# A change to a kernel

A Trainium2 kernel in Tile. Each change is traced through the code before it is run; then its result is given, and at the end why.

## The inputs

From the reference program:

~~~python
D_MODEL = 2048
BATCH = 1
SEQ = 256
DEPTH = 2
PLE_DIM = 256
N_EVEN = (DEPTH + 1) // 2
N_ODD = DEPTH // 2
CHUNK = 64
CONV_W = 4
EPS = 1e-6
A_DK = 128
A_WIDTH = D_MODEL // 2
A_HEADS = A_WIDTH // A_DK
A_DV = A_WIDTH // A_HEADS
A_QK = A_HEADS * A_DK
B_WIDTH = D_MODEL // 2
B_BLOCK = 128
B_BLOCKS = B_WIDTH // B_BLOCK
LRU_C = 8.0
C_DK = 128
C_DV = 256
C_WIDTH = D_MODEL
C_HEADS = C_WIDTH // C_DV
C_QK = C_HEADS * C_DK
EVEN_IN = 2 * A_QK + 2 * A_WIDTH + 2 * B_WIDTH
EVEN_MIX = A_WIDTH + B_WIDTH
ODD_IN = 2 * C_QK + 3 * C_WIDTH + 2 * C_HEADS
ODD_MIX = C_WIDTH
D_MIX = D_MODEL
SSD_INNER = D_MIX // 2
SSD_HEAD_DIM = 64
SSD_HEADS = SSD_INNER // SSD_HEAD_DIM
SSD_GROUPS = 2
SSD_HEADS_PER_GROUP = SSD_HEADS // SSD_GROUPS
SSD_STATE = 128
SSD_CONV = 4
SSD_CHUNK = 128
SSD_CONV_DIM = SSD_INNER + 2 * SSD_GROUPS * SSD_STATE
DT_MIN = 0.001
DT_MAX = 0.1
MLA_V_HEAD = 128
MLA_HEADS = (D_MIX - SSD_INNER) // MLA_V_HEAD
MLA_NOPE = 128
MLA_ROPE = 64
Q_BLOCK = 128
def setup_inputs(seed=0):
    out = dict(first_inputs(seed))
    for name, value in second_inputs(seed + 1).items():
        if name != "x":
            out[name + "_2"] = value
    return out
def setup_inputs(seed=0):
    import zlib
    import numpy as np
    out = dict(_drawn_inputs(seed))
    spreads = {}
    factors = {'e_norm': 3.027,
     'a_lb_logits': 7.955,
     'a_norm': 4.825,
     'b_b_r': 8.0,
     'b_b_i': 5.205,
     'o_norm': 3.657,
     'c_conv_b': 8.0,
     'c_b_i': 26.386,
     'c_norm': 7.61,
     'ple_norm': 2.953,
     'conv_b_2': 4.54,
     'd_skip_2': 4.789,
     'ssd_norm_g_2': 3.086,
     'q_a_norm_g_2': 8.0,
     'kv_a_norm_g_2': 8.0,
     'mla_q_norm_g_2': 8.0,
     'mla_k_norm_g_2': 8.0,
     'xattn_norm_g_2': 8.0,
     'mem_norm_g_2': 8.0,
     'xq_norm_g_2': 8.0,
     'xk_norm_g_2': 8.0,
     'ffn_norm_g_2': 3.09}
    for name, (base, spread) in spreads.items():
        noise = np.random.default_rng([zlib.crc32(name.encode()), seed]).standard_normal(out[name].shape)
        drawn = base * np.exp(spread * noise) if base else spread * noise
        out[name] = __import__('jax').numpy.asarray(drawn.astype(out[name].dtype))
    for name, factor in factors.items():
        out[name] = (out[name] * factor).astype(out[name].dtype)
    return out
~~~

## The kernel

This version passes the check below. Parts that the changes do not touch are left out, as marked.

~~~python
from contextlib import ExitStack
import numpy as np
import concourse.bass as bass
from concourse import mybir
F32 = mybir.dt.float32
F32R = mybir.dt.float32r
I32 = mybir.dt.int32
U8 = mybir.dt.uint8
AF = mybir.ActivationFunctionType
ALU = mybir.AluOpType
AX = mybir.AxisListType
PSUM = bass.MemoryType.PSUM
T = 256
# ... lines 14 to 20 left out
HGRN_LEVELS = (1, 2, 4, 8, 16, 32, 64)
# ... lines 22 to 27 left out
def _constants():
# ... lines 29 to 44 left out
    masks[:, len(HGRN_LEVELS) * 64:] = np.eye(128)
    return c, masks
def _body(tc, a, cst, msk, out, probe=None):
    nc = tc.nc
    V, S, G, PE = nc.vector, nc.scalar, nc.gpsimd, nc.tensor
    with ExitStack() as ctx:
# ... lines 51 to 59 stand in the diff
        tr_p = pool("tr", 2, space=PSUM)
# ... lines 61 to 68 stand in the diff
            p = one if name in ONCE else sm
            return p.tile(shape, F32, tag=name, name=name)
        def tr_tile(shape):
            return tr_p.tile(shape, F32, tag="tr", name="tr")
        def mx_tile(shape):
            return mx_p.tile(shape, F32, tag="mx", name="mx")
        mm = PE.matmul
# ... lines 76 to 110 left out
        def vc(key, i=0):
            j = col[key] + i
            return vcols[:, j:j + 1]
        with tc.high_priority(offset=1000000):
# ... lines 115 to 118 left out
                first_loads(c)
# ... lines 120 to 182 stand in the diff
            if gain is None:
                S.activation(hi, src, AF.Copy)
                V.tensor_tensor(lo, src, hi.bitcast(F32), ALU.subtract)
            else:
                S.activation(hi, src, AF.Copy, scale=gain)
                V.scalar_tensor_tensor(lo, src, gain, hi.bitcast(F32), ALU.mult, ALU.subtract)
        def to_features(src, gain=None):
            hi, lo = new_pair()
            with hp():
                for b in range(2):
# ... lines 193 to 196 left out
                    if gain is None:
                        split(hi[:, 2 * b:2 * b + 2, :], lo[:, 2 * b:2 * b + 2, :], ps)
                    else:
                        for j in range(2):
                            split(hi[:, 2 * b + j, :], lo[:, 2 * b + j, :], ps[:, j, :], gain(b * 2 + j))
# ... lines 202 to 208 stand in the diff
                n *= s
            S.activation(junk[:, :n], src, AF.Square, accum_out=dst)
# ... lines 211 to 214 left out
        def flat(ap):
            return ap.rearrange("p a b -> p (a b)")
# ... lines 217 to 231 left out
        def res_add(ps, c):
            with hp():
                for m in range(2):
                    hs = h[:, m, c * 512:(c + 1) * 512]
                    V.tensor_tensor(hs, ps[m], hs, ALU.add)
        def res_sumsq(ss, c):
# ... lines 238 to 244 stand in the diff
            return u
        def log1p(dst, z, shape):
            s = small(shape, "lg_s")
            s2 = small(shape, "lg_s2")
            p = small(shape, "lg_p")
# ... lines 250 to 270 left out
        def conv_taps(x, bias, tap, ntile, rows_per_tap, t0, dst):
            for q in range(ntile):
                V.tensor_scalar(
                    dst[:, q, :], x[:, q, :], vc(tap, 3 * rows_per_tap + t0 + q), vc(bias, t0 + q), ALU.mult, ALU.add
                )
                for d in (1, 2, 3):
                    V.scalar_tensor_tensor(
                        dst[:, q, d:], x[:, q, :T - d], vc(tap, (3 - d) * rows_per_tap + t0 + q),
                        dst[:, q, d:], ALU.mult, ALU.add,
                    )
# ... lines 281 to 290 stand in the diff
                    PE.transpose(ps[:, j, m * 128:(m + 1) * 128], pt[:, m, j * 128:(j + 1) * 128], ident)
            split(hl[:, 0], hl[:, 1], ps)
            ss = small([128, 2, 4], "pss")
# ... lines 294 to 300 stand in the diff
                    sumsq(ss[:, m, c:c + 1], u[:, m, :])
                pl.append(u)
            r = row_scale(ss, D)
            for c in range(4):
                for m in range(2):
                    V.scalar_tensor_tensor(
                        pl[c][:, m, :], pl[c][:, m, :], r[:, m:m + 1],
                        gb[c // 2][:, (c % 2) * 512:(c % 2 + 1) * 512], ALU.mult, ALU.mult,
                    )
            return pl
        def ple_gate(i, pairs, pl, after):
            for c in range(4):
                ps = tokens_by_cols(reader(pairs), K16, a["ple_gate_w"][i], c * 512, 512)
                with hp():
                    for m in range(2):
                        sg = wtile([128, 512], "sg")
                        S.activation(sg, ps[m], AF.Sigmoid)
                        V.tensor_tensor(sg, sg, pl[c][:, m, :], ALU.mult)
                        hs = h[:, m, c * 512:(c + 1) * 512]
# ... lines 320 to 332 left out
        xp = []
# ... lines 334 to 338 left out
        xt = reader(xp)
        w_in = a["e_w_in"][0]
        load_cols(16, [
            ("lb", rows("a_lb_logits")), ("bcw", rows("b_conv_w", 0)),
            ("bcb", rows("b_conv_b")), ("bbr", rows("b_b_r")), ("bbi", rows("b_b_i")),
# ... lines 344 to 350 stand in the diff
        oml = one.tile([128, 8], F32, name="oml")
        sp4 = one.tile([128, 8], F32, name="sp4")
# ... lines 353 to 357 left out
        V.tensor_tensor(le[:, 0, :], l0, lmx, ALU.subtract)
# ... lines 359 to 367 left out
        V.tensor_scalar(sp4, sp4, 4.0, None, ALU.mult)
# ... lines 369 to 375 stand in the diff
            k = evac_rbc(ps, rbc, "k")
            pf = sg
            S.activation(pf, k, AF.Sigmoid)
            S.activation(k, k, AF.Sigmoid, scale=-1.0)
            for j in range(4):
                i = hf * 4 + j
# ... lines 382 to 395 stand in the diff
            G.memset(pb, 0.0)
            for n, m in enumerate(HGRN_LEVELS + (128,)):
                def halves(u):
                    return flat(u).rearrange("p (b two m) -> p b two m", two=2, m=m)
                qd = wtile([128, 512], "qd")
                V.tensor_tensor(
                    qd.rearrange("p (b m) -> p b m", m=m), halves(q)[:, :, 1, :], halves(pf)[:, :, 1, :], ALU.mult
                )
# ... lines 404 to 413 stand in the diff
                    with hp():
                        for j in range(4):
                            for st in range(2):
                                mm(
                                    sc[:, j, st, :], kd[:, j, st * 128:(st + 1) * 128],
# ... lines 419 to 437 left out
                else:
                    sc = mx_tile([128, 4, 128])
                    with hp():
                        for j in range(4):
                            mm(sc[:, j, :], kd[:, j, 0:128], qd[:, j * 128:(j + 1) * 128], start=True, stop=True)
                    S.copy(pa[:, :, 128:256], sc)
            eye = mk[:, len(HGRN_LEVELS) * 64:].unsqueeze(1).to_broadcast([128, 4, 128])
            for st in range(2):
                sc = mx_tile([128, 4, 128])
                with hp():
                    for j in range(4):
# ... lines 449 to 455 stand in the diff
                with hp():
                    for j in range(4):
                        vs = slice(j * 128, (j + 1) * 128)
                        if m == 0:
                            mm(o[:, j, :], pa[:, j, 0:128], v[:, 0, vs], start=True, stop=True)
                        else:
                            mm(o[:, j, :], pa[:, j, 128:256], v[:, 0, vs], start=True, stop=False)
                            mm(o[:, j, :], pb[:, j, :], v[:, 1, vs], start=False, stop=True)
                S.copy(y[:, m, :], flat(o))
# ... lines 465 to 467 left out
            rsqrt(flat(rs), flat(ss), 8, 1.0 / 128)
# ... lines 469 to 475 stand in the diff
                    V.scalar_tensor_tensor(g[:, m, :], ps[m], r[:, m:m + 1], g[:, m, :], ALU.mult, ALU.mult)
            for m in range(2):
                for j in range(4):
                    s = slice(j * 128, (j + 1) * 128)
                    V.scalar_tensor_tensor(y[:, m, s], y[:, m, s], rs[:, m, j:j + 1], g[:, m, s], ALU.mult, ALU.mult)
            return to_features(
                lambda m, j: y[:, m, j * 128:(j + 1) * 128], lambda j: vc("a_norm", hf * 4 + j)
            )
# ... lines 484 to 496 stand in the diff
                    with hp():
                        for j in range(2):
                            mm(gp[:, j, :], bw[:, g, b * 2 + j, :], xc[:, b * 2 + j, :], start=True, stop=True)
                    for j in range(2):
                        q = b * 2 + j
                        S.activation(dst[:, q, :], gp[:, j, :], AF.Sigmoid, bias=vc(bias, hf * 4 + q))
# ... lines 503 to 525 stand in the diff
            hi, lo = new_pair()
            split(hi, lo, z)
            return hi, lo
# ... lines 529 to 539 left out
        pl = ple(0)
        def mix_out(yp, ks, w, gain, ss=None, add_after=None):
            xp = []
# ... lines 543 to 553 left out
        xp = []
# ... lines 555 to 562 left out
        xt = reader(xp)
# ... lines 564 to 598 left out
        def lane_broadcast(src, i, n, dst):
            mm(dst, cc[0:n, C_IDENT + i:C_IDENT + i + 1].to_broadcast([n, 128]), src, start=True, stop=True)
        bcum = small([128, 2, 8], "bcum")
        gt = one.tile([128, 2, 8], F32, name="gt")
        cumsum_rows(bcum, lf, 8)
        V.tensor_tensor(gt, li, bcum, ALU.subtract)
# ... lines 605 to 611 stand in the diff
        with hp():
            for m in range(2):
                PE.transpose(ps[:, m, :], mlane[:8, m * 128:(m + 1) * 128], cc[:8, C_IDENT:C_IDENT + 8])
        V.tensor_tensor(em, ps, bcum, ALU.add)
        S.activation(em, em, AF.Exp, scale=-1.0)
# ... lines 617 to 630 stand in the diff
            return v
        def mlstm_half(hf):
# ... lines 633 to 635 left out
            yn = []
            ss = small([128, 2, 4], "mss")
            den = small([128, 2, 4], "mden")
            for c in range(2):
                e = [wtile([128, 384], "e") for _ in range(2)]
                for j in range(2):
# ... lines 642 to 648 left out
                    V.scalar_tensor_tensor(
                        e[j][:, 256:384], mb[:, 128:256], gt[:, 1, hd:hd + 1], cc[:, C_PBIG:C_PBIG + 128],
                        ALU.subtract, ALU.max,
# ... lines 652 to 655 left out
                    with hp():
# ... lines 657 to 663 stand in the diff
                        o = mx_tile([128, 257])
                        with hp():
# ... lines 666 to 669 left out
                            for src, rhs in ((slice(0, 256), None), (slice(256, 257), ones[:, 0:1])):
                                for n, (lt, st) in enumerate(parts):
# ... lines 672 to 678 left out
                yn.append(y)
# ... lines 680 to 685 left out
            rsqrt(flat(s8), flat(dd), 8, 1.0 / 256)
# ... lines 687 to 693 stand in the diff
                    for m in range(2):
# ... lines 695 to 697 left out
                        else:
                            sg = wtile([128, 512], "sg")
                            S.activation(sg, ps[m], AF.Sigmoid, scale=r[:, m:m + 1])
                            V.scalar_tensor_tensor(sg, ps[m], r[:, m:m + 1], sg, ALU.mult, ALU.mult)
# ... lines 702 to 708 left out
            return to_features(
                lambda m, j: y[:, m, j // 2, (j % 2) * 128:(j % 2 + 1) * 128], lambda j: vc("c_norm", c * 4 + j)
            )
        res = [mlstm_half(hf) for hf in range(2)]
        yp = [mlstm_out(c, res[c // 2][0][c % 2], res[c // 2][1]) for c in range(4)]
        if probe: probe("y1T", yp)
# ... lines 715 to 721 stand in the diff
        ss2 = small([128, 2, 4], "ss2")
        xp = []
        block2_cols(0)
        def after1(c):
            res_sumsq(ss, c)
            with hp():
                for m in range(2):
                    hs = h[:, m, c * 512:(c + 1) * 512]
# ... lines 730 to 757 left out
        V.tensor_scalar(turns, turns, ROUND, None, ALU.subtract)
# ... lines 759 to 761 left out
        S.activation(cos, sin, AF.Sin, scale=0.5)
        S.activation(sin, sin, AF.Sin)
# ... lines 764 to 770 stand in the diff
            rbc = broadcast_rows(r)
            xt = reader(xp)
            if l == 0:
# ... lines 774 to 779 stand in the diff
                for m in range(2):
                    g1, g2 = rgain[:, n, 0:32], rgain[:, n, 32:64]
                    for t, (cs, gg) in enumerate(((cos, g1), (sin, g2), (cos, g2), (sin, g1))):
# ... lines 783 to 790 stand in the diff
                lo_c, hi_c = c * 368, (c + 1) * 368
                ps = tokens_by_cols(xt, K16, w_in2, 2560 + lo_c, 368)
                with hp():
                    for m in range(2):
                        for n, (s0, s1, dst) in enumerate(segs):
# ... lines 796 to 802 left out
            def chained(ss, n, width, base, name):
                c0 = small([128, 2, n], name)
# ... lines 805 to 815 left out
            for n, src in enumerate((qa, kva)):
                for m in range(2):
                    sumsq(ssl[:, m, n:n + 1], src[:, m, :])
            qap = to_features(lambda m, j: qa[:, m, j * 128:(j + 1) * 128], lambda j: vc(f"qa{l}", j))
            kvp = to_features(lambda m, j: kva[:, m, j * 128:(j + 1) * 128], lambda j: vc(f"kva{l}", j))
            cl = chained(ssl, 2, 512, lambda m: r[:, m:m + 1].to_broadcast([128, 2]), "cl")
# ... lines 822 to 833 stand in the diff
                with hp():
                    mm(sc[:, 0:256], bg[:, 0:128], cg, start=True, stop=True)
                    mm(sc[:, 256:384], bg[:, 128:256], cg[:, 128:256], start=True, stop=True)
                S.copy(cbm[:, g, :], sc)
            dt = one.tile([128, 2, 16], F32, tag="dt", name="dt")
            da = small([128, 2, 16], "da")
            acum = one.tile([128, 2, 16], F32, tag="acum", name="acum")
# ... lines 841 to 845 left out
            cumsum_rows(acum, da, 16)
# ... lines 847 to 854 stand in the diff
                for m in range(2):
                    pv = ps[m].rearrange("p (a b) -> p a b", a=2)
                    hs = slice(c * 2, c * 2 + 2)
                    with hp():
                        S.copy(qn[m][:, hs, :], pv[:, :, 0:128])
# ... lines 860 to 867 stand in the diff
                for m in range(2):
                    pv = ps[m].rearrange("p (a b) -> p a b", a=2)
                    hs = slice(c * 2, c * 2 + 2)
                    with hp():
                        V.tensor_copy(kn[m][:, hs, :], pv[:, :, 0:128])
                        S.activation(vv[m][:, hs, :], pv[:, :, 128:256], AF.Copy, scale=cl[:, m, 1:2])
                    for j in range(2):
                        sumsq(ssk[:, m, c * 2 + j:c * 2 + j + 1], kn[m][:, c * 2 + j, :])
# ... lines 876 to 903 left out
            rsqrt(flat(ck), flat(ckn), 16, 1.0 / 192)
# ... lines 905 to 915 stand in the diff
                    ckr[:, m, :].unsqueeze(2).to_broadcast([128, 8, 64]), ALU.mult,
# ... lines 917 to 926 stand in the diff
# ... lines 927 to 930 left out
                    S.activation(dst[b // 2][:, (b % 2) * 2:(b % 2) * 2 + 2, :], ps, AF.Copy, scale=vc(gk))
            for src, dst in ((qrr, qrT), (krr, krT)):
# ... lines 933 to 959 left out
            for pr in range(4):
                if pr % 2 == 0:
                    hi, lo = new_pair()
                    mla.append((hi, lo))
                op = mx_tile([128, 2, T])
                for j in range(2):
# ... lines 966 to 988 left out
                    with hp():
                        mm(op[:, j, :], vv[0][:, hd, :], pt[:, 0:256], start=True, stop=False)
                        mm(op[:, j, 128:256], vv[1][:, hd, :], pt[:, 256:384], start=False, stop=True)
                b = (pr % 2) * 2
                split(hi[:, b:b + 2, :], lo[:, b:b + 2, :], op)
            yssd = []
# ... lines 995 to 1008 stand in the diff
                    gs = slice(g * 8, g * 8 + 8)
                    xv = xtm[:, m, :].rearrange("p (a b) -> p a b", a=8)
                    G.tensor_tensor(
                        xdt[:, m, :].rearrange("p (a b) -> p a b", a=8), xv, per_head(dt[:, m, gs]), ALU.mult
                    )
# ... lines 1014 to 1020 stand in the diff
                        with hp():
                            lane_broadcast(alane, hd, 16, ab)
                        V.scalar_tensor_tensor(
                            e[:, j, 0:256], ab, acum[:, 0, hd:hd + 1], cc[:, C_PBIG:C_PBIG + 256],
                            ALU.subtract, ALU.max,
# ... lines 1026 to 1049 left out
            for g in range(2):
# ... lines 1051 to 1061 left out
                ypair.append(to_features(
                    lambda m, j: y[:, m, j * 128:(j + 1) * 128], lambda j: vc(f"ssd{l}", g * 4 + j)
# ... lines 1064 to 1066 left out
            xp = mix_out(ypair + mla, K16[8:] + K16[:8], a["w_out_2"][l], lambda i: vc(f"xn{l}", i), ss)
            if probe: probe(f"bm{l}", h)
            if probe and probe.stop == f"bm{l}": return
# ... lines 1070 to 1076 stand in the diff
                for m in range(2):
                    sumsq(ssm[:, m, c:c + 1], mu[:, m, :])
                mp.append(to_features(
                    lambda m, j: mu[:, m, j * 128:(j + 1) * 128], lambda j: vc(f"mn{l}", c * 4 + j)
# ... lines 1081 to 1083 left out
            V.tensor_reduce(ms, ssm, AX.X, ALU.add)
# ... lines 1085 to 1091 stand in the diff
                        S.copy(u[:, m, :], ps[m])
                    for j in range(4):
                        sumsq(s4[:, m, j:j + 1], u[:, m, j * 128:(j + 1) * 128])
# ... lines 1095 to 1101 stand in the diff
                        for j in range(2):
                            for m in range(2):
                                s = (b * 2 + j) * 128
# ... lines 1105 to 1110 stand in the diff
                for j in range(4):
# ... lines 1112 to 1124 stand in the diff
                        for j in range(2):
                            mm(ps[:, j, :], xqT[:, b * 2 + j, m * 128:(m + 1) * 128], xkT[:, b * 2 + j, :],
                               start=True, stop=True)
                    softmax(
                        [(p[:, b * 2 + j, :], ps[:, j, :]) for j in range(2)], cqx[:, m, b * 2:b * 2 + 2], "xa"
# ... lines 1130 to 1136 stand in the diff
            hi, lo = new_pair()
            for b in range(2):
# ... lines 1139 to 1153 left out
                split(hi[:, b * 2:b * 2 + 2, :], lo[:, b * 2:b * 2 + 2, :], op)
            ss = small([128, 2, 4], "ss")
            xp = mix_out([(hi, lo)], [0, 1, 2, 3], a["w_xo_2"][l], lambda i: vc(f"ffn{l}", i), ss)
# ... lines 1157 to 1159 left out
            rbc = broadcast_rows(r)
# ... lines 1161 to 1167 stand in the diff
                    gg = evac_rbc(ps, rbc, "gg")
                    with hp():
                        S.activation(gg, gg, AF.Silu)
                    ps = cols_by_tokens(xt, K16, a["w_up_2"][l], c * 512)
                    uu = evac_rbc(ps, rbc, "uu")
                    hi, lo = new_pair()
                    with hp():
                        V.tensor_tensor(uu, uu, gg, ALU.mult)
                        split(hi, lo, uu)
                    acts.append((hi, lo))
                at = reader(acts, c0 * 4)
# ... lines 1179 to 1188 stand in the diff
            if probe: probe(f"bf{l}", h)
            if probe and probe.stop == f"bf{l}": return
            xp = nxt
# ... lines 1192 to 1202 left out
        return nc.dram_tensor(name, arr.shape, mybir.dt.from_np(arr.dtype), kind="ExternalInput").ap()
# ... lines 1204 to 1213 left out
~~~

## The check

Each version is built for the chip and then run in the instruction-level simulator with its race detector on. The run must end, and the outputs must be finite and agree with the reference within bounds. A version can fail by a data race, a semaphore race, a deadlock, NaN or inf, wrong values, a read of memory that it has not written, or a refusal by the build. The simulator fills memory that was never written with NaN and refuses most reads of bytes that still belong to an earlier tile. Tile gives a tile its slot at its first write; tiles of one tag take their slots in the order in which the code first writes them, while other ready work may be reordered; a deadlock over slots is found when the kernel is built.

## Change 1, to the kernel above

~~~diff
--- before.py
+++ after.py
@@ -51,9 +51,11 @@
         def pool(name, bufs, **kw):
             return ctx.enter_context(tc.tile_pool(name=name, bufs=bufs, **kw))
         one = pool("one", 1)
-        raw_p = pool("raw", 3)
-        hl_p = pool("hl", 5)
-        u_p = pool("u", 25)
+        raw_p = pool("raw", 4)
+        hl_p = pool("hl", 4)
+        t_p = pool("t", 14)
+        d_p = pool("d", 7)
+        u_p = pool("u", 8)
         w_p = pool("w", 4)
         sm = pool("sm", 2)
         acc_p = pool("acc", 4, space=PSUM)
@@ -61,8 +63,10 @@
         mx_p = pool("mx", 2, space=PSUM)
         def hp():
             return tc.high_priority(offset=4000)
-        def unit(shape, dt=F32, name="u"):
+        def unit(shape, name="u", dt=F32):
             return u_p.tile(shape, dt, tag="u", name=name)
+        def dunit(shape, name="d"):
+            return d_p.tile(shape, F32, tag="d", name=name)
         def wtile(shape, name="w"):
             return w_p.tile(shape, F32, tag="w", name=name)
         def small(shape, name):
@@ -120,63 +124,43 @@
             V.memset(mh, -0.5)
         def wload(w, k0, nk, n0, nn):
             with hp():
-                raw = raw_p.tile([128, 4, 512], F32, tag="raw", name="raw")
+                raw = raw_p.tile([128, 2, 512], F32, tag="raw", name="raw")[:, :nk, :nn]
                 nc.sync.dma_start(
-                    raw[:, :nk, :nn],
-                    w[k0 * 128:(k0 + nk) * 128, n0:n0 + nn].rearrange("(k p) n -> p k n", p=128),
+                    raw, w[k0 * 128:(k0 + nk) * 128, n0:n0 + nn].rearrange("(k p) n -> p k n", p=128)
                 )
-                res = []
-                for i in range(0, nk, 2):
-                    e = min(i + 2, nk)
-                    hi = hl_p.tile([128, 2, 512], F32R, tag="hi", name="whi")
-                    lo = hl_p.tile([128, 2, 512], F32R, tag="lo", name="wlo")
-                    S.activation(hi[:, :e - i, :nn], raw[:, i:e, :nn], AF.Copy)
-                    V.tensor_tensor(
-                        lo[:, :e - i, :nn], raw[:, i:e, :nn], hi[:, :e - i, :nn].bitcast(F32), ALU.subtract
-                    )
-                    res += [(k0 + i + j, hi[:, j, :], lo[:, j, :]) for j in range(e - i)]
-            return res
+                hi = hl_p.tile([128, 2, 512], F32R, tag="hi", name="whi")[:, :nk, :nn]
+                lo = hl_p.tile([128, 2, 512], F32R, tag="lo", name="wlo")[:, :nk, :nn]
+                S.activation(hi, raw, AF.Copy)
+                V.tensor_tensor(lo, raw, hi.bitcast(F32), ALU.subtract)
+            return [(k0 + j, hi[:, j, :], lo[:, j, :]) for j in range(nk)]
         def groups(ks):
-            res, i = [], 0
-            while i < len(ks):
-                j = i
-                while j + 1 < len(ks) and ks[j + 1] == ks[j] + 1 and j + 1 - i < 4:
-                    j += 1
-                res.append((ks[i], j + 1 - i))
-                i = j + 1
-            return res
+            return [(ks[i], min(2, len(ks) - i)) for i in range(0, len(ks), 2)]
         def tokens_by_cols(xt, ks, w, n0, nn):
-            ps = [acc_p.tile([128, 512], F32, tag="acc", name="acc") for _ in range(2)]
-            i, last = 0, len(ks) - 1
+            ps = [acc_p.tile([128, 512], F32, tag="acc", name="acc")[:, :nn] for _ in range(2)]
             for k0, nk in groups(ks):
                 for k, hi, lo in wload(w, k0, nk, n0, nn):
                     xh, xl = xt(k)
                     for m in range(2):
                         s = slice(m * 128, m * 128 + 128)
-                        mm(ps[m][:, :nn], xh[:, s], hi[:, :nn], start=i == 0, stop=False)
-                        mm(ps[m][:, :nn], xh[:, s], lo[:, :nn], start=False, stop=False)
-                        mm(ps[m][:, :nn], xl[:, s], hi[:, :nn], start=False, stop=i == last)
-                    i += 1
-            return [p[:, :nn] for p in ps]
+                        mm(ps[m], xh[:, s], hi, start=k == ks[0], stop=False)
+                        mm(ps[m], xh[:, s], lo, start=False, stop=False)
+                        mm(ps[m], xl[:, s], hi, start=False, stop=k == ks[-1])
+            return ps
         def cols_by_tokens(xt, ks, w, n0):
-            ps = [acc_p.tile([128, 512], F32, tag="acc", name="acc") for _ in range(4)]
-            i, n = 0, len(ks)
+            ps = [acc_p.tile([128, 512], F32, tag="acc", name="acc")[:, :T] for _ in range(4)]
             for k0, nk in groups(ks):
                 tiles = wload(w, k0, nk, n0, 512)
-                for b in range(0, nk, 2):
-                    pair = tiles[b:b + 2]
-                    for q in range(4):
-                        s = slice(q * 128, q * 128 + 128)
-                        for j, (k, hi, lo) in enumerate(pair):
-                            xh, xl = xt(k)
-                            mm(ps[q][:, :T], hi[:, s], xh, start=i + j == 0, stop=False)
-                            mm(ps[q][:, :T], hi[:, s], xl, start=False, stop=False)
-                            mm(ps[q][:, :T], lo[:, s], xh, start=False, stop=i + j == n - 1)
-                    i += len(pair)
-            return [p[:, :T] for p in ps]
+                for q in range(4):
+                    s = slice(q * 128, q * 128 + 128)
+                    for k, hi, lo in tiles:
+                        xh, xl = xt(k)
+                        mm(ps[q], hi[:, s], xh, start=k == ks[0], stop=False)
+                        mm(ps[q], hi[:, s], xl, start=False, stop=False)
+                        mm(ps[q], lo[:, s], xh, start=False, stop=k == ks[-1])
+            return ps
         K16 = list(range(KT))
         def new_pair():
-            return unit([128, 4, T], F32R, "thi"), unit([128, 4, T], F32R, "tlo")
+            return tuple(t_p.tile([128, 4, T], F32R, tag="t", name=n) for n in ("thi", "tlo"))
         def reader(pairs, k_off=0):
             return lambda k: (pairs[(k - k_off) // 4][0][:, k % 4, :], pairs[(k - k_off) // 4][1][:, k % 4, :])
         def split(hi, lo, src, gain=None):
@@ -202,7 +186,7 @@
             return hi, lo
         def h_tile(c):
             return lambda m, j: h[:, m, c * 512 + j * 128:c * 512 + (j + 1) * 128]
-        junk = one.tile([128, 512], F32, name="junk")
+        junk = one.tile([128, 512], mybir.dt.bfloat16, name="junk")
         def sumsq(dst, src):
             n = 1
             for s in src.shape[1:]:
@@ -238,7 +222,7 @@
             for m in range(2):
                 sumsq(ss[:, m, c:c + 1], h[:, m, c * 512:(c + 1) * 512])
         def evac_rbc(ps, rbc, name):
-            u = unit([128, 4, T], F32, name)
+            u = dunit([128, 4, T], name)
             with hp():
                 for q in range(4):
                     V.tensor_tensor(u[:, q, :], ps[q], rbc, ALU.mult)
@@ -281,10 +265,10 @@
         def ple(i):
             pt = wtile([128, 2, T], "pt")
             load(pt, a["p"][i, 0].rearrange("(m p) n -> p m n", p=128))
-            gb = [unit([128, 1024], F32, "pgain") for _ in range(2)]
+            gb = [unit([128, 1024], "pgain") for _ in range(2)]
             for j in range(2):
                 load(gb[j], a["ple_norm"][i, j * 1024:(j + 1) * 1024].partition_broadcast(128))
-            hl = unit([128, 2, 2, T], F32R, "pT")
+            hl = unit([128, 2, 2, T], "pT", F32R)
             ps = tr_tile([128, 2, T])
             for j in range(2):
                 for m in range(2):
@@ -294,7 +278,7 @@
             pl = []
             for c in range(4):
                 pp = tokens_by_cols(lambda k: (hl[:, 0, k, :], hl[:, 1, k, :]), [0, 1], a["ple_w"][i], c * 512, 512)
-                u = unit([128, 2, 512], F32, "pl")
+                u = unit([128, 2, 512], "pl")
                 for m in range(2):
                     with hp():
                         V.tensor_copy(u[:, m, :], pp[m])
@@ -344,7 +328,7 @@
             ("lam", rows("b_lambda")), ("a_norm", rows("a_norm")), ("o_norm", rows("o_norm")),
         ])
         load(cc[:, 256:N_CST], cst[:, 256:N_CST])
-        mkf = unit([128, len(HGRN_LEVELS) * 64 + 128], F32, "mkf")
+        mkf = unit([128, len(HGRN_LEVELS) * 64 + 128], "mkf")
         load(mkf, msk)
         V.tensor_copy(mk, mkf)
         lb = one.tile([128, 8], F32, name="lb")
@@ -369,7 +353,7 @@
         def hgrn_half(hf):
             ps = cols_by_tokens(xt, K16, w_in, hf * 512)
             q = evac_rbc(ps, rbc, "q")
-            sg = unit([128, 4, T], F32, "sg")
+            sg = unit([128, 4, T], "sg")
             S.activation(sg, q, AF.Sigmoid)
             V.tensor_tensor(q, q, sg, ALU.mult)
             ps = cols_by_tokens(xt, K16, w_in, 1024 + hf * 512)
@@ -382,14 +366,15 @@
                 V.tensor_scalar(pf[:, j, :], pf[:, j, :], oml[:, i:i + 1], lb[:, i:i + 1], ALU.mult, ALU.add)
                 V.tensor_scalar(k[:, j, :], k[:, j, :], oml[:, i:i + 1], None, ALU.mult)
             ps = tokens_by_cols(xt, K16, w_in, 2048 + hf * 512, 512)
-            v = unit([128, 2, 512], F32, "v")
+            v = dunit([128, 2, 512], "v")
             with hp():
                 for m in range(2):
                     S.activation(v[:, m, :], ps[m], AF.Copy, scale=r[:, m:m + 1])
             return q, k, pf, v
         def hgrn_mix(q, k, pf, v):
-            sf = unit([128, 4, T], F32, "sf")
-            pa = unit([128, 4, T], F32, "pa")
+            sf = unit([128, 4, T], "sf")
+            pa = unit([128, 4, T], "pa")
+            kds = [unit([128, 4, T], "kd") for _ in range(2)]
             pb = wtile([128, 4, 128], "pb")
             G.memset(sf, 1.0)
             G.memset(pa, 0.0)
@@ -404,10 +389,10 @@
                 if m == 1:
                     kd = k
                 elif m < 128:
-                    kd = unit([128, 4, T], F32, "kd")
+                    kd = kds[n % 2]
                     G.tensor_tensor(kd, k, sf, ALU.mult)
                 else:
-                    kd = unit([128, 4, T], F32, "kd")
+                    kd = kds[n % 2]
                     V.tensor_tensor(kd[:, :, 0:128], k[:, :, 0:128], sf[:, :, 0:128], ALU.mult)
                 if m < 128:
                     sc = mx_tile([128, 4, 2, 64])
@@ -449,7 +434,7 @@
                         s = slice(st * 128, (st + 1) * 128)
                         mm(sc[:, j, :], k[:, j, s], q[:, j, s], start=True, stop=True)
                 V.copy_predicated(pa[:, :, 0:128] if st == 0 else pb, eye, sc)
-            y = unit([128, 2, 512], F32, "y")
+            y = flat(sf).rearrange("p (m n) -> p m n", m=2)
             ss = small([128, 2, 4], "hss")
             for m in range(2):
                 o = mx_tile([128, 4, 128])
@@ -469,7 +454,7 @@
             return y, rs
         def hgrn_out(hf, y, rs):
             ps = tokens_by_cols(xt, K16, w_in, 3072 + hf * 512, 512)
-            g = unit([128, 2, 512], F32, "g")
+            g = dunit([128, 2, 512], "g")
             with hp():
                 for m in range(2):
                     S.activation(g[:, m, :], ps[m], AF.Sigmoid, scale=r[:, m:m + 1])
@@ -484,13 +469,13 @@
         def lru_mix(hf):
             ps = cols_by_tokens(xt, K16, w_in, 4096 + hf * 512)
             xb = evac_rbc(ps, rbc, "xb")
-            xc = unit([128, 4, T], F32, "xc")
+            xc = unit([128, 4, T], "xc")
             conv_taps(xb, "bcb", "bcw", 4, 8, hf * 4, xc)
-            bw = unit([128, 2, 4, 128], F32, "bw")
+            bw = unit([128, 2, 4, 128], "bw")
             for g, nm in enumerate(("b_w_r", "b_w_i")):
                 load(bw[:, g], a[nm][0, hf * 4:(hf + 1) * 4].rearrange("n c d -> c n d"))
-            th = unit([128, 4, T], F32, "th")
-            gi = unit([128, 4, T], F32, "gi")
+            th = unit([128, 4, T], "th")
+            gi = unit([128, 4, T], "gi")
             for g, (dst, bias) in enumerate(((th, "bbr"), (gi, "bbi"))):
                 for b in range(2):
                     gp = mx_tile([128, 2, T])
@@ -503,23 +488,23 @@
             for q in range(4):
                 S.activation(th[:, q, :], th[:, q, :], AF.Tanh, scale=sp4[:, hf * 4 + q:hf * 4 + q + 1])
             G.tensor_tensor(gi, gi, xc, ALU.mult)
-            rec = unit([128, 4, T], F32, "rec")
+            rec = unit([128, 4, T], "rec")
             V.tensor_scalar(rec, th, 1.0, None, ALU.add)
             V.reciprocal(rec, rec)
-            aa = unit([128, 4, T], F32, "aa")
+            aa = unit([128, 4, T], "aa")
             V.tensor_scalar(aa, th, -1.0, 1.0, ALU.mult, ALU.add)
             V.tensor_tensor(aa, aa, rec, ALU.mult)
             S.activation(th, th, AF.Sqrt)
             V.scalar_tensor_tensor(th, th, 2.0, rec, ALU.mult, ALU.mult)
             V.tensor_tensor(th, th, gi, ALU.mult)
-            hs = unit([128, 4, T], F32, "hs")
+            hs = rec
             for q in range(4):
                 V.tensor_tensor_scan(hs[:, q, :], aa[:, q, :], th[:, q, :], 0.0, ALU.mult, ALU.add)
             return hs
         def lru_out(hf, hs):
             ps = cols_by_tokens(xt, K16, w_in, 5120 + hf * 512)
             z = evac_rbc(ps, rbc, "z")
-            sg = unit([128, 4, T], F32, "sg")
+            sg = unit([128, 4, T], "sg")
             S.activation(sg, z, AF.Sigmoid)
             V.tensor_tensor(z, z, hs, ALU.mult)
             V.tensor_tensor(z, z, sg, ALU.mult)
@@ -605,7 +590,7 @@
         gl = rows_to_lanes(gt, 8)
         glane = one.tile([16, T], F32, tag="lane0", name="glane")
         V.tensor_copy(glane[:8, :], gl)
-        mlane = one.tile([16, T], F32, name="mlane")
+        mlane = glane
         V.tensor_tensor_scan(mlane[:8, :], glane[:8, :], glane[:8, :], 0.0, ALU.max, ALU.max)
         em = one.tile([128, 2, 8], F32, name="em")
         ps = tr_tile([128, 2, 8])
@@ -617,14 +602,14 @@
         def qk_part(c):
             ps = cols_by_tokens(xt, K16, w_in1, c * 512)
             x = evac_rbc(ps, rbc, "qk")
-            y = unit([128, 4, T], F32, "qkc")
+            y = unit([128, 4, T], "qkc")
             conv_taps(x, "ccb", "ccw", 4, 16, c * 4, y)
             S.activation(x, y, AF.Sigmoid)
             V.tensor_tensor(y, y, x, ALU.mult)
             return y
         def v_part(c):
             ps = tokens_by_cols(xt, K16, w_in1, 2048 + c * 512, 512)
-            v = unit([128, 2, 2, 256], F32, "v")
+            v = dunit([128, 2, 2, 256], "v")
             with hp():
                 for m in range(2):
                     S.activation(v[:, m].rearrange("p a b -> p (a b)"), ps[m], AF.Copy, scale=r[:, m:m + 1])
@@ -657,7 +642,7 @@
                         mm(sc[:, 0:256], kh[:, 0:128], qh, start=True, stop=True)
                         mm(sc[:, 256:384], kh[:, 128:256], qh[:, 128:256], start=True, stop=True)
                     V.scalar_tensor_tensor(e[j], sc, 128.0 ** -0.5, e[j], ALU.mult, ALU.mult)
-                y = unit([128, 2, 2, 256], F32, "yn")
+                y = unit([128, 2, 2, 256], "yn")
                 for j in range(2):
                     i = c * 2 + j
                     for m in range(2):
@@ -687,7 +672,7 @@
             V.tensor_tensor(s8, s8, dn, ALU.mult)
             return yn, s8
         def mlstm_out(c, y, s8):
-            g = unit([128, 2, 2, 256], F32, "g")
+            g = dunit([128, 2, 2, 256], "g")
             for n, off in ((0, 4096), (1, 6144)):
                 ps = tokens_by_cols(xt, K16, w_in1, off + c * 512, 512)
                 with hp():
@@ -715,7 +700,7 @@
         pl = ple(1)
         hp_ = mix_out(yp, K16, a["o_w_out"][0], None)
         if probe: probe("mix1", h)
-        gfb = [unit([128, 1024], F32, "gfb") for _ in range(2)]
+        gfb = [unit([128, 1024], "gfb") for _ in range(2)]
         for j in range(2):
             load(gfb[j], a["final_norm"][j * 1024:(j + 1) * 1024].partition_broadcast(128))
         ss = small([128, 2, 4], "ss")
@@ -764,7 +749,6 @@
         V.tensor_tensor(cos, cos, cos, ALU.mult)
         V.tensor_scalar(cos, cos, -2.0, 1.0, ALU.mult, ALU.add)
         mixcols = one.tile([128, 3, 16], F32, name="mixcols")
-        rgain = one.tile([128, 2, 64], F32, name="rgain")
         rtab = one.tile([128, 2, 2, 4, 32], F32, name="rtab")
         for l in range(2):
             w_in2 = a["w_in_2"][l]
@@ -774,6 +758,7 @@
                 block2_cols(1)
             for n, nm in enumerate(("dt_bias_2", "a_log_2", "d_skip_2")):
                 load(mixcols[:, n, :], a[nm][l].partition_broadcast(128))
+            rgain = wtile([128, 2, 64], "rgain")
             for n, nm in enumerate(("mla_q_norm_g_2", "mla_k_norm_g_2")):
                 load(rgain[:, n, :], a[nm][l, 128:192].partition_broadcast(128))
             for n in range(2):
@@ -783,8 +768,8 @@
                         G.tensor_tensor(rtab[:, n, m, t, :], cs[:, m, :], gg, ALU.mult)
             S.activation(mixcols[:, 1, :], mixcols[:, 1, :], AF.Exp)
             dtr = small([128, 2, 16], "dtr")
-            qa = unit([128, 2, 512], F32, "qa")
-            kva = unit([128, 2, 512], F32, "kva")
+            qa = dunit([128, 2, 512], "qa")
+            kva = dunit([128, 2, 512], "kva")
             kr = one.tile([128, 2, 64], F32, tag="kr", name="kr")
             segs = ((0, 16, dtr), (16, 528, qa), (528, 1040, kva), (1040, 1104, kr))
             for c in range(3):
@@ -822,12 +807,12 @@
             def ssd_conv(c):
                 ps = cols_by_tokens(xt, K16, w_in2, 1024 + c * 512)
                 x = evac_rbc(ps, rbc, "xbc")
-                y = unit([128, 4, T], F32, "xbcc")
+                y = unit([128, 4, T], "xbcc")
                 conv_taps(x, f"scb{l}", f"scw{l}", 4, 12, c * 4, y)
                 S.activation(y, y, AF.Silu)
                 return y
             bc = ssd_conv(2)
-            cbm = unit([128, 2, 384], F32, "cbm")
+            cbm = unit([128, 2, 384], "cbm")
             for g in range(2):
                 sc = mx_tile([128, 384])
                 bg, cg = bc[:, g, :], bc[:, 2 + g, :]
@@ -847,8 +832,8 @@
             al = rows_to_lanes(acum, 16)
             alane = one.tile([16, T], F32, tag="lane0", name="alane")
             V.tensor_copy(alane, al)
-            qn = [unit([128, 8, 128], F32, "qn") for _ in range(2)]
-            qr = unit([128, 2, 8, 64], F32, "qr")
+            qn = [dunit([128, 8, 128], "qn") for _ in range(2)]
+            qr = dunit([128, 2, 8, 64], "qr")
             ssq = small([128, 2, 8], "ssq")
             for c in range(4):
                 ps = tokens_by_cols(reader([qap]), [0, 1, 2, 3], a["w_q_b_2"][l], c * 384, 384)
@@ -860,8 +845,8 @@
                         V.tensor_copy(qr[:, m, hs, :], pv[:, :, 128:192])
                         for j in range(2):
                             sumsq(ssq[:, m, c * 2 + j:c * 2 + j + 1], pv[:, j, :])
-            kn = [unit([128, 8, 128], F32, "kn") for _ in range(2)]
-            vv = [unit([128, 8, 128], F32, "vv") for _ in range(2)]
+            kn = [dunit([128, 8, 128], "kn") for _ in range(2)]
+            vv = [dunit([128, 8, 128], "vv") for _ in range(2)]
             ssk = small([128, 2, 8], "ssk")
             for c in range(4):
                 ps = tokens_by_cols(reader([kvp]), [0, 1, 2, 3], a["w_kv_b_2"][l], c * 512, 512)
@@ -905,11 +890,11 @@
             for m in range(2):
                 V.tensor_scalar(ckn[:, m, :], ck[:, m, :], cl[:, m, 1:2], None, ALU.mult)
                 V.tensor_scalar(ckr[:, m, :], ck[:, m, :], r[:, m:m + 1], None, ALU.mult)
-            qrr = unit([128, 2, 8, 64], F32, "qrr")
+            qrr = unit([128, 2, 8, 64], "qrr")
             rope(qrr, qr, 0, 8)
-            kr1 = one.tile([128, 2, 64], F32, tag="kr1", name="kr1")
+            kr1 = wtile([128, 2, 64], "kr1")
             rope(kr1.unsqueeze(2), kr.unsqueeze(2), 1, 1)
-            krr = unit([128, 2, 8, 64], F32, "krr")
+            krr = unit([128, 2, 8, 64], "krr")
             for m in range(2):
                 V.tensor_tensor(
                     krr[:, m], kr1[:, m, :].unsqueeze(1).to_broadcast([128, 8, 64]),
@@ -917,10 +902,10 @@
                 )
                 for j in range(8):
                     V.tensor_scalar(kn[m][:, j, :], kn[m][:, j, :], ckn[:, m, j:j + 1], None, ALU.mult)
-            qT = [unit([128, 4, T], F32, "qT") for _ in range(2)]
-            kT = [unit([128, 4, T], F32, "kT") for _ in range(2)]
-            qrT = unit([128, 4, T], F32, "qrT")
-            krT = unit([128, 4, T], F32, "krT")
+            qT = [unit([128, 4, T], "qT") for _ in range(2)]
+            kT = [unit([128, 4, T], "kT") for _ in range(2)]
+            qrT = unit([128, 4, T], "qrT")
+            krT = unit([128, 4, T], "krT")
             for src, dst, gk in ((qn, qT, f"mq{l}"), (kn, kT, f"mk{l}")):
                 for b in range(4):
                     ps = tr_tile([128, 2, T])
@@ -995,14 +980,14 @@
             ssy = small([128, 2, 2], "ssy")
             for g in range(2):
                 xs = ssd_conv(g)
-                xtm = unit([128, 2, 512], F32, "xtm")
+                xtm = unit([128, 2, 512], "xtm")
                 for m in range(2):
                     ps = tr_tile([128, 512])
                     with hp():
                         for j in range(4):
                             PE.transpose(ps[:, j * 128:(j + 1) * 128], xs[:, j, m * 128:(m + 1) * 128], ident)
                     S.copy(xtm[:, m, :], ps)
-                xdt = unit([128, 2, 512], F32, "xdt")
+                xdt = unit([128, 2, 512], "xdt")
                 for m in range(2):
                     def per_head(ap):
                         return ap.unsqueeze(2).to_broadcast([128, 8, 64])
@@ -1014,7 +999,7 @@
                     G.tensor_tensor(xv, xv, per_head(mixcols[:, 2, gs]), ALU.mult)
                 pts = []
                 for hh in range(4):
-                    e = unit([128, 2, 384], F32, "e")
+                    e = unit([128, 2, 384], "e")
                     for j in range(2):
                         hd = g * 8 + hh * 2 + j
                         ab = tr_tile([128, T])
@@ -1070,7 +1055,7 @@
             ssm = small([128, 2, 4], "ssm")
             mp = []
             for c in range(4):
-                mu = unit([128, 2, 512], F32, "mem")
+                mu = unit([128, 2, 512], "mem")
                 load(
                     mu, a["mem_2"][0, :, c * 512:(c + 1) * 512].rearrange("(m p) n -> p m n", p=128)
                 )
@@ -1085,7 +1070,7 @@
             rsqrt(rm, ms, 2, 1.0 / D)
             r = row_scale(ss, D)
             def heads_norm(ps, rr, nm):
-                u = unit([128, 2, 512], F32, nm)
+                u = dunit([128, 2, 512], nm)
                 s4 = small([128, 2, 4], nm + "s")
                 for m in range(2):
                     with hp():
@@ -1095,7 +1080,7 @@
                 c4 = chained(s4, 4, 128, lambda m: rr[:, m:m + 1].to_broadcast([128, 4]), nm + "c")
                 return u, c4
             def heads_T(u, gain, nm):
-                t = unit([128, 4, T], F32, nm)
+                t = unit([128, 4, T], nm)
                 for b in range(2):
                     ps = tr_tile([128, 2, T])
                     with hp():
@@ -1105,6 +1090,10 @@
                                 PE.transpose(ps[:, j, m * 128:(m + 1) * 128], u[:, m, s:s + 128], ident)
                     S.activation(t[:, b * 2:b * 2 + 2, :], ps, AF.Copy, scale=gain)
                 return t
+            ps = tokens_by_cols(reader(xp), K16, a["w_xq_2"][l], 0, 512)
+            xq, cqx = heads_norm(ps, r, "xq")
+            V.tensor_scalar(cqx, cqx, 128.0 ** -0.5, None, ALU.mult)
+            xqT = heads_T(xq, vc(f"xq{l}"), "xqT")
             ps = tokens_by_cols(reader(mp), K16, a["w_xk_2"][l], 0, 512)
             xk, ckx = heads_norm(ps, rm, "xk")
             for m in range(2):
@@ -1112,13 +1101,9 @@
                     s = slice(j * 128, (j + 1) * 128)
                     V.tensor_scalar(xk[:, m, s], xk[:, m, s], ckx[:, m, j:j + 1], None, ALU.mult)
             xkT = heads_T(xk, vc(f"xk{l}"), "xkT")
-            ps = tokens_by_cols(reader(xp), K16, a["w_xq_2"][l], 0, 512)
-            xq, cqx = heads_norm(ps, r, "xq")
-            V.tensor_scalar(cqx, cqx, 128.0 ** -0.5, None, ALU.mult)
-            xqT = heads_T(xq, vc(f"xq{l}"), "xqT")
             pu = []
             for m in range(2):
-                p = unit([128, 4, T], F32, "xp")
+                p = unit([128, 4, T], "xp")
                 for b in range(2):
                     ps = mx_tile([128, 2, T])
                     with hp():
@@ -1130,7 +1115,7 @@
                     )
                 pu.append(p)
             ps = tokens_by_cols(reader(mp), K16, a["w_xv_2"][l], 0, 512)
-            xv = unit([128, 2, 512], F32, "xv")
+            xv = dunit([128, 2, 512], "xv")
             with hp():
                 for m in range(2):
                     S.activation(xv[:, m, :], ps[m], AF.Copy, scale=rm[:, m:m + 1])
@@ -1161,7 +1146,7 @@
             xt = reader(xp)
             ss = small([128, 2, 4], "ss")
             nxt = []
-            for c0, c1 in ((0, 6), (6, 11)):
+            for c0, c1 in ((0, 3), (3, 6), (6, 9), (9, 11)):
                 acts = []
                 for c in range(c0, c1):
                     ps = cols_by_tokens(xt, K16, a["w_gate_2"][l], c * 512)
@@ -1179,10 +1164,10 @@
                 for c in range(4):
                     ps = tokens_by_cols(at, list(range(c0 * 4, c1 * 4)), a["w_down_2"][l], c * 512, 512)
                     res_add(ps, c)
-                    if c0 and l == 0:
+                    if c1 == 11 and l == 0:
                         nxt.append(to_features(h_tile(c), lambda j: vc("attn1", c * 4 + j)))
                         res_sumsq(ss, c)
-                    if c0 and l == 1:
+                    if c1 == 11 and l == 1:
                         for m in range(2):
                             s = slice(c * 512, (c + 1) * 512)
                             nc.sync.dma_start(out[0, m * 128:(m + 1) * 128, s], h[:, m, s])
~~~

### Trace

1. Hunks in order.
   - Pools: `raw` 3→4, `hl` 5→4, `u` 25→8, new `t` 14 and `d` 7; `unit` swaps its last two arguments.
   - `wload`, `groups`, both matmul loops: two k-tiles per load, start and stop by `k`.
   - `new_pair` goes to tag `t`; `junk` becomes bf16; `evac_rbc` goes to tag `d`.
   - `ple`, HGRN, LRU: `unit`/`dunit` renames, `kds` made once, `y` becomes a view of `sf`, `hs = rec`.
   - mLSTM: `mlane = glane`; `v` and `g` to `d`.
   - Second block: `rgain` and `kr1` to tag `w`; `qa, kva, qn, qr, kn, vv` to `d`.
   - Cross attention: the xq block moves above xk. FFN: four groups of at most three, with `c1 == 11`.

2. Space per partition. Before: raw 3×8192, hl 2 tags×5×4096, u 25×4096 = 24576+40960+102400 = 167936. After: raw 4×4096 = 16384, hl 2×4×4096 = 32768, t 57344, d 28672, u 32768, total 167936. `junk`, `rgain`, `kr1` and `mlane` also leave or shrink in `one`, so the footprint falls. The largest tiles of `raw`, `hl`, `t`, `d` and `u`, such as `[128, 8, 128]` and `[128, 4, T]`, are 4096 bytes.

3. Loads and matmuls. `groups(K16)` gives (0,2)…(14,2). In `mix_out`, `K16[8:] + K16[:8]` gives (8,2)…(14,2),(0,2)…(6,2), so no pair straddles the jump. `start=k == ks[0]` fires at k=8 and `stop=k == ks[-1]` at k=7. In `cols_by_tokens` each q has its own 512-fp32 accumulator, one bank, and only its first matmul starts. The Trainium skill's PSUM page says a first_mm clears the bits of the whole bank on the quadrants written; no second group shares these banks. Every slice is written to `:nk, :nn` and read there.

4. Tag `t`, mLSTM. Do 8 input tiles and 8 output tiles exceed 14? By `mlstm_out(3)`, xp holds 8 and three finished pairs hold 6: 14. The fourth pair is first written in `to_features`, after `tokens_by_cols(xt, …)` for c=3. Those matmuls need only xp, weights and accumulators, so xp drains and the pair gets its slots. `mix_out` of eight tiles into eight has the same count, its body being left out.

5. Tag `t`, second block. xp 8, `qap` 2, `kvp` 2 make 12. The `mla` pairs add 4; the last needs `qap`/`kvp` back, whose readers, the q_b and kv_b projections, come earlier. Then xp 8, mla 4, first `ypair` 2 = 14. The second `ypair` needs xp drained; the lines that read its gate (1051 to 1061) are left out.

6. Tag `t`, cross attention. xp 8 plus `mp` 8 is 16. `mp.append(to_features(…))` for c=3 needs two slots, and xp is still to be read by `reader(xp), K16, a["w_xq_2"][l]`, which stands later in code. Is that a cycle? The waiting splits hold both `tr` slots. The xq matmuls use `raw`, `hi`, `lo` and `acc`, not `tr` or `mp`, and they are ready work that may go ahead. Since xq now precedes xk, its weight tiles come first in their tags. After the last xq matmul xp is free, mp[3] is split, `tr` frees, and `heads_T` for xq follows. In the old order xk would have occupied the weight tags while needing mp[3]. The moved block reads `r`, set by `row_scale(ss, D)` above, and `heads_norm` and `heads_T` are defined above it. No cycle remains.

7. Tag `t`, FFN. First group: xp 8 + acts 3×2 = 14. The next group's acts wait for the down projections, which come earlier in code and only need acts already written. Last group (9,11): acts 4, then `nxt` 8 as xp drains, 12. `reader(acts, c0 * 4)` with c0=3 maps k=12 to pair 0, k=23 to pair 2; k%4 holds because the offset is a multiple of 4. `c1 == 11` is true once, so `nxt` gets four entries and the output is stored once per column block.

8. Tag `d`. MLA: `qn` 2, `qr` 1, `kn` 2, `vv` 2 = 7 exactly. `qa`, `kva` and the conv input `xbc` precede them and are drained by `to_features`, `sumsq` and `conv_taps`, none of which needs a later `d` tile. Next `xbc` waits only for `qr`, `qn` or `kn`, consumed by rope and the transposes. FFN uses two at a time; HGRN's `q, k, v` three per half.

9. Tag `u`, MLA. `cbm`, `qrr`, `krr`, `qT` 2, `kT` 2, `qrT`, `krT` are 9. In write order, `qrT` is the eighth once `bc` is drained by the cbm matmuls. `krT` then needs a slot: the loop `((qrr, qrT), (krr, krT))` transposes all of `qrr` first, freeing it. The count closes at 8.

10. Tag `u`, SSD. g=0: `cbm`, `xs`, `xtm`, `xdt` and four `e` are 8. For g=1, if `xtm` of g=0 is kept as the output, `cbm` + two `xtm` + `xdt` + four `e` = 8, with `xs` already drained by the transposes. The output lines (1026 to 1049) are left out. `ple`: 2+1+4 = 7. `gfb` 2 + `pl` 4 = 6. mLSTM: four `yn` plus q and k, 6. LRU: `xc, bw, th, gi, rec, aa`, 6. The order of HGRN and LRU calls (529 to 539) is left out.

11. HGRN reuse. For n=1 `kd = kds[1]`, n=2 `kds[0]`, n=7 (m=128) `kds[1]`; each is written over the span its matmul reads. `sf` is last read by the m=128 `V.tensor_tensor`, then `S.copy(y[:, m, :], flat(o))` overwrites it through the same tile, so the tracked write-after-read orders it. Shape 1024 = 2×512. `hs = rec`: `th` has consumed `rec` before the scan.

12. `mlane = glane`. The scan reads and writes the same addresses, element by element, with both inputs equal to the output; a running maximum needs only the current element and state. The two-port splitting hazard concerns partially overlapping single-source operations, unlike this scan. Printed later readers use `mlane`; the tag's next owner is `alane`, later.

13. `junk` in bf16: does the sum lose precision? `accum_out=dst` stays fp32, and the skill's activation-table page says the accumulator adds fp32 results along the free dim. Only the discarded output is narrowed, in SBUF, where a 2-byte write is legal.

14. `rgain` is loaded wholly before the `rtab` products read it and released after; `kr1` is written by rope, then read into `krr`. Both fit a `w` slot. Rope's temporaries are left out, so the four-slot count for `kr1` cannot be formed.

15. Weighing. No printed line gives a certain fault. The riskiest access is mp[3]'s allocation at 16 wanted against 14 slots, closed by the xq projection standing before xk. Residual risk lies in slot counts through hidden lines, which would appear as a deadlock. The forecast is a pass.

Verdict before the run: it passes the check (chance of passing: 80 in 100).

### Result

The version passed the check.

## Why change 1 passed

A near version was refused by the build:

~~~text
ValueError: Not enough space for pool "w" with 8 kb per partition, max_allocated=0 in MemoryType.SB. There was 5.78125 kb per partition left
  Pool allocated at kernel.py:52
  line 1196, in kernel: _body(tc, aps, cst, msk, out)
  line 50, in _body: with ExitStack() as ctx:
~~~

From that version to this one:

~~~diff
--- before.py
+++ after.py
@@ -56,5 +56,5 @@
         t_p = pool("t", 14)
         d_p = pool("d", 7)
-        u_p = pool("u", 9)
+        u_p = pool("u", 8)
         w_p = pool("w", 4)
         sm = pool("sm", 2)
@@ -187,5 +187,5 @@
         def h_tile(c):
             return lambda m, j: h[:, m, c * 512 + j * 128:c * 512 + (j + 1) * 128]
-        junk = one.tile([128, 512], F32, name="junk")
+        junk = one.tile([128, 512], mybir.dt.bfloat16, name="junk")
         def sumsq(dst, src):
             n = 1
@@ -591,5 +591,5 @@
         glane = one.tile([16, T], F32, tag="lane0", name="glane")
         V.tensor_copy(glane[:8, :], gl)
-        mlane = one.tile([16, T], F32, name="mlane")
+        mlane = glane
         V.tensor_tensor_scan(mlane[:8, :], glane[:8, :], glane[:8, :], 0.0, ALU.max, ALU.max)
         em = one.tile([128, 2, 8], F32, name="em")
@@ -750,5 +750,4 @@
         V.tensor_scalar(cos, cos, -2.0, 1.0, ALU.mult, ALU.add)
         mixcols = one.tile([128, 3, 16], F32, name="mixcols")
-        rgain = one.tile([128, 2, 64], F32, name="rgain")
         rtab = one.tile([128, 2, 2, 4, 32], F32, name="rtab")
         for l in range(2):
@@ -760,4 +759,5 @@
             for n, nm in enumerate(("dt_bias_2", "a_log_2", "d_skip_2")):
                 load(mixcols[:, n, :], a[nm][l].partition_broadcast(128))
+            rgain = wtile([128, 2, 64], "rgain")
             for n, nm in enumerate(("mla_q_norm_g_2", "mla_k_norm_g_2")):
                 load(rgain[:, n, :], a[nm][l, 128:192].partition_broadcast(128))
@@ -893,5 +893,5 @@
             qrr = unit([128, 2, 8, 64], "qrr")
             rope(qrr, qr, 0, 8)
-            kr1 = one.tile([128, 2, 64], F32, tag="kr1", name="kr1")
+            kr1 = wtile([128, 2, 64], "kr1")
             rope(kr1.unsqueeze(2), kr.unsqueeze(2), 1, 1)
             krr = unit([128, 2, 8, 64], "krr")
~~~

The tightest place is SBUF space. The near version differs only in space: `u_p = pool("u", 9)` and four small tiles. Its 4096-byte-slot pools come to 16 + 32 + 56 + 28 + 36 = 168 KiB, against 164 KiB in the starting kernel and in this one. The build then had 5.78125 KiB left where `w_p = pool("w", 4)` wants 4 × 2048 bytes = 8 KiB: short by 2272 bytes.

This version frees 4096 bytes by `u_p = pool("u", 8)`, 1024 by the bf16 `junk`, 1024 by `mlane = glane`, and 512 each by `rgain` and `kr1` moving to existing `w` slots: 7168 bytes. So 12.78125 KiB stand before `w` and 4.78125 after it, for `sm`. By the same sum the starting kernel left 1.78125 KiB for `sm` and passed, so the `u` cut alone likely suffices; not run.

The savings keep values sound: the scan reads each element where it writes it, only the discarded squares are bf16, and `rgain` and `kr1` are written before they are read. By the printed lines of MLA, where nine `u` tiles are named, eight slots hold because `qrr` is transposed before `krT` is written; the pass settles the rest. The rule, that all SBUF pools open together must fit a partition, comes from the message.

On a chip. No chip run of this version is shown, and a pass in the simulator leaves that open.

The trace in hindsight. The forecast was right. Step 2 decided it: 167936 bytes before and after, with `one` smaller by 3072, which is where the near version failed. The remark in step 6 that in the old order xk "would have occupied the weight tags" is a guess: its last two groups need two of four slots in each tag, and that order was not run with these pools. Steps 4, 5, 9, 10 and 14 rested partly on left-out lines (the body of `mix_out`, the gate, later readers of `bc`, the SSD output, rope's temporaries). The pass settles those slot counts for the build, and the in-place scan and bf16 `junk` for the simulator.

To carry over. When pools are re-split, add bufs × largest slot per tag before and after, together with the single-buffer tiles that move or shrink. Then recount the live tiles of the tag that lost slots.
